# Transformer layers with attention, SwiGLU, gated convolution and routed experts

A Trainium2 kernel in raw Bass, and a series of changes to it. Each change is traced through the code, then its result is given.

The kernel runs 256 tokens of width 1024 through attention with a sink, a SwiGLU feed-forward block, a gated depthwise convolution and eight routed experts. Weights arrive as numbered panels in a seven-slot ring `raw`; the scalar engine rounds each into `w_hi`, the vector engine writes the remainder into `w_lo`, and the tensor engine multiplies in three passes. Both split buffers have three slots, and `hi_ready`, `lo_ready` and `panel_used` count panels in order, so each wait names a panel number. Activations are transposed on the tensor engine into PSUM and split in the same way, as in `xT_hi`/`xT_lo` and `hT_hi`/`hT_lo`. All ordering between engines is by hand-placed semaphore increments and waits.

## The inputs

The reference program's inputs, by name, type and shape:

~~~text
x: float32 [1, 256, 1024]
attn_w_qkv: float32 [1, 1024, 1536]
attn_sink: float32 [1, 16]
attn_w_o: float32 [1, 1024, 1024]
conv_pw1_w: float32 [1, 1024, 2048]
conv_pw1_b: float32 [1, 2048]
conv_dw_w: float32 [1, 31, 1024]
conv_dw_b: float32 [1, 1024]
conv_norm_g: float32 [1, 1024]
conv_norm_b: float32 [1, 1024]
conv_pw2_w: float32 [1, 1024, 1024]
conv_pw2_b: float32 [1, 1024]
ffn_w_gate: float32 [1, 1024, 3584]
ffn_w_up: float32 [1, 1024, 3584]
ffn_w_down: float32 [1, 3584, 1024]
moe_router: float32 [1, 1024, 8]
moe_w_gate: float32 [1, 8, 1024, 3584]
moe_w_up: float32 [1, 8, 1024, 3584]
moe_w_down: float32 [1, 8, 3584, 1024]
ln_mix_g: float32 [2, 1024]
ln_mix_b: float32 [2, 1024]
ln_ffn_g: float32 [2, 1024]
ln_ffn_b: float32 [2, 1024]
~~~

## The kernel

This version passes the check below. Parts that the changes do not touch are left out, as marked.

~~~python
from contextlib import ExitStack
import concourse.bass as bass
from concourse import mybir
import numpy as np
P = 128
D = 1024
T = 256
TT = T // P
KT = D // P
HEADS, KV, HD = 16, 4, 64
PAIRS = HEADS // 2
QT = PAIRS + KV // 2
TAPS, HALF_TAPS = 31, 15
FF = 3584
FB = FF // 512
EXPERTS = 8
BANK = 512
PANEL = 2048
RAW, SPLIT = 7, 3
PER_FFN = 6 * FB
LN_EPS = 1e-5
ALPHA = 4.0 ** 0.25
DVE_EARLY, DVE_LATE, POOL_TILE, PE_TILES = (0, 1, 2), (4,), 3, (5, 6, 7)
TAP_GROUP = 4
EARLY_TAPS = 10
N_QKV = 0
N_WO = N_QKV + 6
N_FFN = N_WO + 4
N_PW1 = N_FFN + PER_FFN
N_PW2 = N_PW1 + 8
N_MOE = N_PW2 + 4
C_ID, C_TRI, C_ONE, C_IOTA = 0, 128, 256, 384
C_MASK = C_IOTA + 256
C_COS = C_MASK + 512
C_SIN = C_COS + TT * 32
C_NSIN = C_SIN + TT * 32
C_END = C_NSIN + TT * 32
def build(nc, x, attn_w_qkv, attn_sink, attn_w_o, conv_pw1_w, conv_pw1_b, conv_dw_w, conv_dw_b,
# ... lines 39 to 43 left out
    ALU, ACT, AX = mybir.AluOpType, mybir.ActivationFunctionType, mybir.AxisListType
    ctx = ExitStack()
    def sb(name, shape, dt=fp32, where=ctx):
        return where.enter_context(nc.sbuf_tensor(name, shape, dt))
    def sem(name):
        return ctx.enter_context(nc.semaphore(name))
    with ctx:
# ... lines 51 to 53 left out
        X = sb("X", [P, TT, D])
# ... lines 55 to 64 left out
        psum = ctx.enter_context(nc.psum_tensor("psum", [P, 8, BANK], fp32))
# ... lines 66 to 122 left out
        combine = sb("combine", [P, TT, EXPERTS + 1])
        combine2 = sb("combine2", [P, TT, EXPERTS])
        chosen = sb("chosen", [P, TT, EXPERTS])
        chosen2 = sb("chosen2", [P, TT, EXPERTS])
        slot = sb("slot", [P, TT, EXPERTS + 1])
        two_tiles = sb("two_tiles", [1, EXPERTS], i32)
        landed = [sem(f"landed{i}") for i in range(RAW)]
        hi_ready = sem("hi_ready")
        lo_ready = sem("lo_ready")
        panel_used = sem("panel_used")
        x_in = [sem(f"x_in{half}") for half in range(2)]
        ident_in = sem("ident_in")
        consts_in = sem("consts_in")
# ... lines 136 to 145 left out
        rstd_ready = sem("rstd_ready")
        xT_psum, xT_hi_ready, xT_lo_ready = sem("xT_psum"), sem("xT_hi_ready"), sem("xT_lo_ready")
        rope_terms, rope_added, v_ready = sem("rope_terms"), sem("rope_added"), sem("v_ready")
        qkT_psum, qkT_act, qkT_dve = sem("qkT_psum"), sem("qkT_act"), sem("qkT_dve")
        scores, masked, maxed, exped = sem("scores"), sem("masked"), sem("maxed"), sem("exped")
        probs_ready = sem("probs_ready")
        pT_psum, pT_act = sem("pT_psum"), sem("pT_act")
        o_psum, o_hi, o_lo = sem("o_psum"), sem("o_hi"), sem("o_lo")
        silu_done, h_ready = sem("silu_done"), sem("h_ready")
        hT_psum, hT_hi_ready, hT_lo_ready = sem("hT_psum"), sem("hT_hi_ready"), sem("hT_lo_ready")
        pads_zero, conv_colsT, taps_ready = sem("pads_zero"), sem("conv_colsT"), sem("taps_ready")
        sig_done, glu_done = sem("sig_done"), sem("glu_done")
        diag_ready, diag_used = sem("diag_ready"), sem("diag_used")
        conv_act, conv_dve, conv_pool = sem("conv_act"), sem("conv_dve"), sem("conv_pool")
# ... lines 160 to 163 left out
        crstd_diag, crstd_psum = sem("crstd_diag"), sem("crstd_psum")
        act_out, z_hi, z_lo = sem("act_out"), sem("z_hi"), sem("z_lo")
        x_scaled = sem("x_scaled")
        logits_psum, gate_arg_ready, gate_exp_ready = sem("logits_psum"), sem("gate_arg_ready"), sem("gate_exp_ready")
# ... lines 168 to 181 left out
        def number_of(n0, per, e):
            return n0 if e is None else e * per + n0
        def number(n0, e):
            return number_of(n0, PER_FFN, e)
        def landed_at(n0, e):
            if n0 < N_MOE:
                return 16 * dmas_before[n0]
            return number_of(16 * (seen[n0 % RAW] + 1 + (n0 - N_MOE) // RAW), 16 * PER_FFN // RAW, e)
        def wide(w, half, c):
            return w[half * 512:half * 512 + 512, c * 512:c * 512 + 512].rearrange("(k p) n -> p k n", p=P)
        def tall(w, i):
            return w[i * 256:i * 256 + 256, :].rearrange("(k p) n -> p k n", p=P)
        def raw_as(n0, k):
            return raw[:, n0 % RAW, :].rearrange("p (k n) -> p k n", k=k)
# ... lines 196 to 205 left out
        FFN_AT = {what: k for k, what in enumerate(ffn_panels())}
        G_B, U_B, Y_B = (0, 1), (2, 3), ((4, 5), (6, 7))
        XT_BANK = (4, 4, 0, 4)
        def gather_bank(turn, i):
            return 2 * i if isinstance(turn, int) else (0, 0, 2, 2)[i]
        def bank(i, a=0, b=BANK):
            return psum[:, i, a:b]
        def heads_view(ap):
            return ap.rearrange("p (h s d) -> p h s d", s=2, d=HD // 2)
        def rope_table(col, tt, n):
            t = consts[:, col + tt * 32:col + tt * 32 + 32]
            return t.unsqueeze(1).unsqueeze(1).broadcast_to([P, n, 2, 32]) if col == C_COS else \
                t.unsqueeze(1).broadcast_to([P, n, 32])
# ... lines 219 to 221 left out
            def load(n0, e, dst_src):
                if n0 >= RAW:
                    sp.wait_ge(lo_ready, number(n0 - RAW + 1, e))
                for dst, src in dst_src:
                    sp.dma_start(dst, src).then_inc(landed[n0 % RAW], 16)
            def load_ffn(first, e, w_gate, w_up, w_down):
                for k, (kind, j, half) in enumerate(ffn_panels()):
                    if kind == "down":
                        src, dst = tall(w_down, 2 * j + half), raw_as(first + k, 2)
                    else:
                        src, dst = wide(w_gate if kind == "gate" else w_up, half, j), raw_as(first + k, 4)
                    load(first + k, e, [(dst, src)])
# ... lines 234 to 265 left out
        def _(pool):
            pool.dma_start(sink[:, :], attn_sink[0].partition_broadcast(P)).then_inc(sink_in, 16)
            def load_norm(i, g, b):
                if i:
                    pool.wait_ge(x_ready, 4 * i)
                pool.dma_start(ln_gb[:, 0, :], g.partition_broadcast(P)).then_inc(gb_in, 16)
                pool.dma_start(ln_gb[:, 1, :], b.partition_broadcast(P)).then_inc(gb_in, 16)
            load_norm(0, ln_mix_g[0], ln_mix_b[0])
            nc.gpsimd.memset(minus_half[:, :], -0.5).then_inc(half_set, 1)
            for c in range(3):
                for tt in range(TT):
# ... lines 277 to 282 left out
                    else:
                        a = a.rearrange("p (b g d) -> p b g d", b=2, d=HD)
                        b = b.rearrange("p (b g d) -> p b g d", b=2, d=HD)
                        o = roped[:, tt, 4 * c:4 * c + 4, :].rearrange("p g (b d) -> p b g d", b=2)
                    nc.gpsimd.tensor_tensor(o, a, b, ALU.add).then_inc(rope_added, 1)
            def root(i):
                pool.wait_ge(half_set, 1)
                for tt in range(TT):
                    pool.wait_ge(var_ready, 2 * i + tt + 1)
                    nc.gpsimd.tensor_tensor(rstd[:, tt:tt + 1], var_eps[:, tt:tt + 1],
                                            minus_half[:, tt:tt + 1], ALU.pow).then_inc(rstd_ready, 1)
            root(0)
            load_norm(1, ln_ffn_g[0], ln_ffn_b[0])
            nc.gpsimd.memset(glu[:, :, :], 0.0).then_inc(pads_zero, 1)
            nc.gpsimd.memset(tap_rows[:, :], 0.0).then_inc(pads_zero, 1)
            nc.gpsimd.memset(mean_w[:, :], 1.0 / D).then_inc(pads_zero, 1)
            pool.wait_ge(pads_zero, 2)
            pool.dma_start(tap_rows[0:TAPS, :], conv_dw_w[0]).then_inc(conv_in, 16)
# ... lines 301 to 307 left out
            pool.wait_ge(xT_psum, 12)
            nc.gpsimd.tensor_scalar(X[:, :, :], X[:, :, :], ALPHA, None, ALU.mult).then_inc(x_scaled, 1)
            pool.wait_ge(x_scaled, 1)
            pool.wait_ge(conv_in, 96)
            for tt in range(TT):
                nc.gpsimd.tensor_tensor(X[:, tt, :], X[:, tt, :], pw2_b[:, :], ALU.add).then_inc(x_scaled, 1)
            m = POOL_TILE
            pool.wait_ge(taps_ready, 2)
            pool.wait_ge(glu_done, 4)
            nc.gpsimd.tensor_scalar(cv[:, m, :], glu[:, m, 0:T], taps[:, m, 0:1], conv_cols[:, 16 + m:17 + m],
                                    ALU.mult, ALU.add).then_inc(conv_pool, 1)
            with pool.Fori(1, TAPS) as tap:
# ... lines 320 to 323 left out
                pool.wait_ge(pool_term_ready, tap)
                nc.gpsimd.tensor_tensor(cv[:, m, :], cv[:, m, :], pool_term[:, :], ALU.add).then_inc(conv_pool, 1)
            pool.wait_ge(cvar_ready, 1)
            nc.gpsimd.tensor_tensor(cv_rstd[:, :], cv_var[:, :], minus_half[:, :], ALU.pow).then_inc(crstd_ready, 1)
            root(2)
            load_norm(3, ln_ffn_g[1], ln_ffn_b[1])
            nc.gpsimd.memset(ye_hi[:, :, :].bitcast(fp32), 0.0).then_inc(ye_hi_ready, 1)
            nc.gpsimd.memset(ye_lo[:, :, :].bitcast(fp32), 0.0).then_inc(ye_lo_ready, 1)
            nc.gpsimd.memset(pickT[:, :, :].bitcast(fp32), 0.0).then_inc(pickT_ready, 1)
            nc.gpsimd.memset(slot[:, :, :], -1.0).then_inc(moe_zero, 1)
            nc.gpsimd.memset(combine[:, :, :], 0.0).then_inc(moe_zero, 1)
            pool.wait_ge(logits_psum, 1)
            nc.gpsimd.tensor_scalar(y_acc[:, :, :], X[:, :, :], ALPHA, None, ALU.mult).then_inc(y_added, 1)
            root(3)
        @block.scalar
        def _(act):
            def round_panel(n0, e=None):
                act.wait_ge(landed[n0 % RAW], landed_at(n0, e))
                if n0 >= SPLIT:
                    act.wait_ge(panel_used, number(n0 - SPLIT + 1, e))
                nc.scalar.activation(w_hi[:, n0 % SPLIT, :], raw[:, n0 % RAW, :], ACT.Copy).then_inc(hi_ready, 1)
            def round_xT(r):
                for b in range(4):
                    act.wait_ge(xT_psum, 4 * r + b + 1)
                    nc.scalar.activation(xT_hi[:, 2 * b:2 * b + 2, :].rearrange("p k t -> p (k t)"),
                                         bank(XT_BANK[r] + b),
                                         ACT.Copy).then_inc(xT_hi_ready, 1)
            round_xT(0)
            for n in range(6):
                round_panel(n)
            for tt in range(TT):
                act.wait_ge(rope_terms, 5 + tt)
                nc.scalar.activation(v[:, tt, :], bank(4 + tt, 256), ACT.Copy).then_inc(v_ready, 1)
            round_panel(N_WO)
            for b in (0, 2, 4):
                act.wait_ge(qkT_psum, b + 1)
                nc.scalar.activation(qkT[:, 2 * b:2 * b + 2, :].rearrange("p k t -> p (k t)"), bank(b),
                                     ACT.Copy).then_inc(qkT_act, 1)
            round_panel(N_WO + 1)
            round_panel(N_WO + 2)
            for s in range(PAIRS + 2):
                if s < PAIRS:
                    k = s % 3
                    act.wait_ge(maxed, s + 1)
                    if s >= 3:
                        act.wait_ge(probs_ready, s - 2)
# ... lines 370 to 372 left out
                    nc.scalar.activation(sink_exp[:, k, :], sink_arg[:, k, :], ACT.Exp).then_inc(exped, 1)
                if 1 <= s < PAIRS + 1:
                    j = s - 1
                    act.wait_ge(pT_psum, j + 1)
                    if j >= 2:
                        act.wait_ge(o_psum, j - 1)
                    nc.scalar.activation(pT[:, j % 2, :, :, :].rearrange("p b k t -> p b (k t)"), psum[:, 4:6, :],
                                         ACT.Copy).then_inc(pT_act, 1)
                if s >= 2:
                    j = s - 2
                    act.wait_ge(o_psum, j + 1)
                    nc.scalar.activation(xT_hi[:, j, :], bank(6 + j % 2, 0, T), ACT.Copy).then_inc(o_hi, 1)
            round_panel(N_WO + 3)
            round_panel(N_FFN)
            round_xT(1)
            def swiglu(first, e, nt, q0):
                def q(j):
                    return number_of(q0 + j, FB, e)
                def panel(kind, j, half):
                    if e is None and kind == "gate" and j == 0 and half == 0:
                        return
                    round_panel(first + FFN_AT[kind, j, half], e)
                def round_hT(j):
                    act.wait_ge(hT_psum, q(j) + 1)
                    nc.scalar.activation(hT_hi[:, 0:nt].rearrange("p t k n -> p t (k n)"), psum[:, 2:2 + nt, :],
                                         ACT.Copy).then_inc(hT_hi_ready, 1)
                for j in range(FB):
                    if j or e is None:
                        panel("gate", j, 0)
                        panel("gate", j, 1)
                    if j:
                        round_hT(j - 1)
                    panel("up", j, 0)
                    panel("up", j, 1)
                    act.wait_ge(panel_used, number(first + FFN_AT["gate", j, 1] + 1, e))
                    if e is not None or j:
                        act.wait_ge(h_ready, q(j))
                    nc.scalar.activation(h_silu[:, 0:nt, :], psum[:, 0:nt, :], ACT.Silu).then_inc(silu_done, 1)
                    if e is not None and j == 1:
                        act.wait_ge(pickT_psum, e + 1)
                        nc.scalar.activation(pickT[:, :, :].rearrange("p s t -> p (s t)"), bank(4),
                                             ACT.Copy).then_inc(pickT_ready, 1)
                    if j:
                        panel("down", j - 1, 0)
# ... lines 417 to 424 left out
                if e is not None:
# ... lines 426 to 430 left out
                    nc.scalar.activation(ye_hi[:, 0:nt, :].rearrange("p s (k n) -> p (s k) n", k=2),
                                         psum[:, 4:4 + 2 * nt, :], ACT.Copy).then_inc(ye_hi_ready, 1)
            def copy_gathered(turn, i):
                act.wait_ge(xg_psum, turn * 4 + (i + 1))
                nc.scalar.activation(xg_hi[:, 2 * i:2 * i + 2, :].rearrange("p k t -> p (k t)"),
                                     bank(gather_bank(turn, i)),
                                     ACT.Copy).then_inc(xg_hi_ready, 1)
            swiglu(N_FFN, None, TT, 0)
            round_panel(N_PW1)
            act.wait_ge(conv_colsT, 1)
            nc.scalar.activation(conv_cols[:, :], bank(0, 0, 40), ACT.Copy).then_inc(taps_ready, 1)
            nc.scalar.activation(taps[:, :, :].rearrange("p k t -> p (k t)"), bank(1, 0, KT * 32),
                                 ACT.Copy).then_inc(taps_ready, 1)
            round_panel(N_PW1 + 1)
            round_xT(2)
            act.wait_ge(taps_ready, 2)
            for n in range(N_PW1 + 2, N_PW1 + 8):
                round_panel(n)
                if n in (N_PW1 + 2, N_PW1 + 6):
                    c = (n - N_PW1) // 4
                    act.wait_ge(panel_used, n)
                    if c:
                        act.wait_ge(glu_done, 4)
                    for m in range(4):
                        col = 8 + 4 * c + m
                        nc.scalar.activation(sig[:, m, :], bank(4 + m, 0, T), ACT.Sigmoid,
                                             bias=conv_cols[:, col:col + 1]).then_inc(sig_done, 1)
            for t, m in enumerate(PE_TILES):
                def diagonal(i, tap, group):
                    if t or group is not None:
                        before = (32 * t if group is None else group * TAP_GROUP + 32 * t) + i + 1 - TAP_GROUP
                        act.wait_ge(diag_used, before)
                    nc.scalar.activation(diag[:, i, :], ident, ACT.Copy, scale=tap).then_inc(diag_ready, 1)
                for i in range(TAP_GROUP):
                    diagonal(i, taps[:, m, i:i + 1], None)
                with act.Fori(1, 32 // TAP_GROUP) as group:
                    for i in range(TAP_GROUP):
                        diagonal(i, taps[:, m, bass.ds(group * TAP_GROUP + i, 1)], group)
            for t, m in enumerate(PE_TILES):
                act.wait_ge(diag_used, 32 * (t + 1))
                nc.scalar.activation(cv[:, m, :], bank(t, 0, T), ACT.Identity,
                                     bias=conv_cols[:, 16 + m:17 + m]).then_inc(conv_act, 1)
            for i in range(2):
                act.wait_ge(centred, i + 1)
                nc.scalar.activation(cv_sq[:, 4 * i:4 * i + 4, :], cv[:, 4 * i:4 * i + 4, :],
                                     ACT.Square).then_inc(squared, 1)
            for n in range(N_PW2, N_PW2 + 3):
                round_panel(n)
            for i in range(4):
                act.wait_ge(scaled, i + 1)
                for m in (2 * i, 2 * i + 1):
                    nc.scalar.activation(cv_sq[:, m, :], cv[:, m, :], ACT.Silu, scale=conv_cols[:, 24 + m:25 + m],
                                         bias=conv_cols[:, 32 + m:33 + m]).then_inc(act_out, 1)
                act.wait_ge(act_out, 2 * i + 2)
                nc.scalar.activation(xT_hi[:, 2 * i:2 * i + 2, :], cv_sq[:, 2 * i:2 * i + 2, :], ACT.Copy).then_inc(z_hi, 1)
            round_panel(N_PW2 + 3)
            round_panel(N_MOE)
            round_panel(N_MOE + 1)
            for b in (0, 2):
                act.wait_ge(xT_psum, 12 + b + 1)
                nc.scalar.activation(router_x[:, 2 * b:2 * b + 2, :].rearrange("p k t -> p (k t)"), bank(4 + b),
                                     ACT.Copy).then_inc(rx_act, 1)
            act.wait_ge(x_ready, 12)
            nc.scalar.activation(xT_hi[:, :, :].rearrange("p k t -> p (k t)"), X[:, :, :].rearrange("p t d -> p (t d)"),
                                 ACT.Copy).then_inc(x_hi_ready, 1)
            act.wait_ge(gate_arg_ready, 1)
            nc.scalar.activation(gate_exp[:, :], gate_arg[:, :], ACT.Exp).then_inc(gate_exp_ready, 1)
            act.wait_ge(moe_zero, 2)
            for i in range(4):
                copy_gathered(0, i)
            act.wait_ge(routed, 1)
            with act.Fori(0, EXPERTS) as e:
                both_tiles = act.value_load(two_tiles[0:1, bass.ds(e, 1)], min_val=0, max_val=1)
                with act.If(both_tiles > 0):
                    swiglu(N_MOE, e, TT, FB)
                with act.Else():
                    swiglu(N_MOE, e, 1, FB)
        @block.vector
        def _(dve):
            steps = [0]
            def step(ins):
                steps[0] += 1
                ins.then_inc(dve_done, 1)
                dve.wait_ge(dve_done, steps[0])
            def rest_panel(n0, e=None):
                dve.wait_ge(hi_ready, number(n0 + 1, e))
                if n0 >= SPLIT:
                    dve.wait_ge(panel_used, number(n0 - SPLIT + 1, e))
                nc.vector.tensor_tensor(w_lo[:, n0 % SPLIT, :], raw[:, n0 % RAW, :],
                                        w_hi[:, n0 % SPLIT, :].bitcast(fp32), ALU.subtract).then_inc(lo_ready, 1)
            def rest_xT(r):
                for b in range(4):
                    dve.wait_ge(xT_hi_ready, 4 * r + b + 1)
                    d = slice(2 * b, 2 * b + 2)
                    nc.vector.tensor_tensor(xT_lo[:, d, :].rearrange("p k t -> p (k t)"), bank(XT_BANK[r] + b),
                                            xT_hi[:, d, :].rearrange("p k t -> p (k t)").bitcast(fp32),
                                            ALU.subtract).then_inc(xT_lo_ready, 1)
# ... lines 528 to 539 left out
                    nc.vector.tensor_tensor(heads_view(rope_cos[:, i % 2, 0:n * HD]), src,
                                            rope_table(C_COS, tt, n), ALU.mult)
                    dst = heads_view(rope_sin[:, i % 2, 0:n * HD])
                    nc.vector.tensor_tensor(dst[:, :, 0, :], src[:, :, 1, :], rope_table(C_NSIN, tt, n), ALU.mult)
                    nc.vector.tensor_tensor(dst[:, :, 1, :], src[:, :, 0, :], rope_table(C_SIN, tt, n),
                                            ALU.mult).then_inc(rope_terms, 1)
            for b in (1, 3):
                dve.wait_ge(qkT_psum, b + 1)
                nc.vector.tensor_copy(qkT[:, 2 * b:2 * b + 2, :].rearrange("p k t -> p (k t)"),
                                      bank(b)).then_inc(qkT_dve, 1)
            rest_panel(N_WO)
            dve.wait_ge(sink_in, 16)
            step(nc.vector.tensor_scalar(neg_sink[:, :], sink[:, :], -1.0, None, ALU.mult))
            mask = consts[:, C_MASK:C_MASK + 512].unsqueeze(1).broadcast_to([P, 2, 512])
            for s in range(PAIRS + 3):
                if s < PAIRS:
                    k = s % 3
                    dve.wait_ge(scores, s + 1)
                    if s >= 3:
                        dve.wait_ge(pT_psum, s - 2)
                    for b in range(2):
                        nc.vector.scalar_tensor_tensor(
# ... lines 562 to 622 left out
            def summed(i, panels):
                return lambda tt, k: dve.wait_ge(panel_used, panels) if tt and k else \
                    dve.wait_ge(half_summed, 3 * i + 2 * tt + k + 1)
            layer_norm(0, lambda tt, k: bank(2 * tt + k), ALPHA, summed(0, N_WO + 4))
            rest_xT(1)
            def swiglu(first, e, nt, q0):
                def q(j):
                    return number_of(q0 + j, FB, e)
                def panel(kind, j, half):
                    if e is None and kind == "gate" and j == 0 and half == 0:
                        return
                    rest_panel(first + FFN_AT[kind, j, half], e)
                def rest_hT(j):
                    dve.wait_ge(hT_hi_ready, q(j) + 1)
                    flat = lambda t: t[:, 0:nt].rearrange("p t k n -> p t (k n)")
                    nc.vector.tensor_tensor(flat(hT_lo), psum[:, 2:2 + nt, :], flat(hT_hi).bitcast(fp32),
                                            ALU.subtract).then_inc(hT_lo_ready, 1)
                for j in range(FB):
# ... lines 641 to 643 left out
                    if j:
                        rest_hT(j - 1)
                    if e is not None and j == 1:
                        add_scattered(e, 0)
                    panel("up", j, 0)
                    if e is not None and j == 1:
                        add_scattered(e, 1)
                    panel("up", j, 1)
                    if e is not None and j == 2:
                        dve.wait_ge(pickT_psum, e + 1)
                        one_hot(bass.ds(e + 1, 1))
                    if j:
                        panel("down", j - 1, 0)
                        panel("down", j - 1, 1)
                    dve.wait_ge(panel_used, number(first + FFN_AT["up", j, 1] + 1, e))
                    dve.wait_ge(silu_done, q(j) + 1)
                    if e is not None or j:
                        dve.wait_ge(hT_psum, q(j))
                    nc.vector.tensor_tensor(h[:, 0:nt, :], h_silu[:, 0:nt, :], psum[:, 2:2 + nt, :],
                                            ALU.mult).then_inc(h_ready, 1)
                if e is not None:
                    copy_gathered(e + 1, 0)
                panel("down", FB - 1, 0)
                rest_hT(FB - 1)
                if e is not None:
                    copy_gathered(e + 1, 1)
                panel("down", FB - 1, 1)
                if e is not None:
                    rest_panel(first + PER_FFN, e)
                    copy_gathered(e + 1, 2)
                    rest_panel(first + PER_FFN + 1, e)
                    copy_gathered(e + 1, 3)
                    dve.wait_ge(ye_hi_ready, e + 2)
# ... lines 677 to 679 left out
            def copy_gathered(turn, i):
                dve.wait_ge(xg_psum, turn * 4 + (i + 1))
                nc.vector.tensor_copy(xg_lo[:, 2 * i:2 * i + 2, :].rearrange("p k t -> p (k t)"),
                                      bank(gather_bank(turn, i) + 1)).then_inc(xg_lo_ready, 1)
            def one_hot(e):
                for tt in range(TT):
                    last = nc.vector.tensor_scalar(pick[:, tt, :], consts[:, C_IOTA:C_IOTA + T], slot[:, tt, e], None,
                                                   ALU.is_equal)
                last.then_inc(pick_ready, 1)
            def add_scattered(e, tt):
                dve.wait_ge(scattered, e * 2 + (tt + 1))
                for k in range(2):
                    s = slice(512 * k, 512 * k + 512)
                    gate = combine[:, tt, e:e + 1] if e is EXPERTS else combine[:, tt, bass.ds(e, 1)]
                    dve.wait_ge(y_added, e * 4 + 1)
                    nc.vector.scalar_tensor_tensor(y_acc[:, tt, s], bank(4 + 2 * tt + k), gate, y_acc[:, tt, s],
                                                   ALU.mult, ALU.add).then_inc(y_added, 1)
# ... lines 697 to 703 left out
            def gated(c):
                dve.wait_ge(panel_used, N_PW1 + 4 * c + 4)
                for m in range(4):
                    col = 4 * c + m
                    dve.wait_ge(sig_done, col + 1)
                    nc.vector.scalar_tensor_tensor(glu[:, col, HALF_TAPS:HALF_TAPS + T], bank(m, 0, T),
                                                   conv_cols[:, col:col + 1], sig[:, m, :], ALU.add,
                                                   ALU.mult).then_inc(glu_done, 1)
            def convolve(first_tap, taps_end):
                n = len(DVE_EARLY)
# ... lines 714 to 727 left out
            rest_panel(N_PW1 + 6)
            dve.wait_ge(glu_done, 4)
            convolve(0, 4)
            rest_panel(N_PW1 + 7)
            convolve(4, EARLY_TAPS)
            gated(1)
            dve.wait_ge(glu_done, 8)
            (late,) = DVE_LATE
            n_early = len(DVE_EARLY)
# ... lines 737 to 750 left out
            for tap in range(done, TAPS):
                own, first = (tap - done) % 2, tap - done == 1
                target = late_sum[:, :] if own else cv[:, late, :]
                if first:
                    ins = nc.vector.tensor_scalar(target, glu[:, late, tap:tap + T], taps[:, late, tap:tap + 1], None,
                                                  ALU.mult)
                else:
                    dve.wait_ge(conv_late, tap - 1 if tap > done else tap)
                    ins = nc.vector.scalar_tensor_tensor(target, glu[:, late, tap:tap + T], taps[:, late, tap:tap + 1],
                                                         target, ALU.mult, ALU.add)
                ins.then_inc(conv_late, 1)
            dve.wait_ge(conv_late, TAPS)
            nc.vector.tensor_tensor(cv[:, late, :], cv[:, late, :], late_sum[:, :], ALU.add).then_inc(conv_late, 1)
            by_token = lambda b, n: bank(b, 0, T).unsqueeze(1).broadcast_to([P, n, T])
            halves = [slice(4 * i, 4 * i + 4) for i in range(2)]
            quarters = [slice(2 * i, 2 * i + 2) for i in range(4)]
            dve.wait_ge(mean_psum, 1)
            for m in halves:
                nc.vector.tensor_tensor(cv[:, m, :], cv[:, m, :], by_token(4, 4), ALU.subtract).then_inc(centred, 1)
            rest_panel(N_PW2)
            rest_panel(N_PW2 + 1)
            dve.wait_ge(cvar_psum, 1)
            nc.vector.tensor_scalar(cv_var[:, :], psum[:, 5:8:2, 0], LN_EPS, None, ALU.add).then_inc(cvar_ready, 1)
            dve.wait_ge(crstd_ready, 1)
            for tt in range(TT):
                nc.vector.tensor_scalar(diag[:, tt, :], ident, cv_rstd[:, tt:tt + 1], None,
                                        ALU.mult).then_inc(crstd_diag, 1)
            dve.wait_ge(crstd_psum, 1)
            for m in quarters:
                nc.vector.tensor_tensor(cv[:, m, :], cv[:, m, :], by_token(6, 2), ALU.mult).then_inc(scaled, 1)
            for i, m in enumerate(quarters):
                dve.wait_ge(z_hi, i + 1)
                nc.vector.tensor_tensor(xT_lo[:, m, :], cv_sq[:, m, :], xT_hi[:, m, :].bitcast(fp32),
                                        ALU.subtract).then_inc(z_lo, 1)
            rest_panel(N_PW2 + 2)
# ... lines 786 to 806 left out
                                    ALU.subtract).then_inc(gate_arg_ready, 1)
            iota8 = consts[:, C_IOTA:C_IOTA + EXPERTS]
            for tt in range(TT):
                step(nc.vector.tensor_scalar(chosen2[:, tt, :], iota8, top_idx_f[:, tt, 1:2], None, ALU.is_equal))
                step(nc.vector.scalar_tensor_tensor(chosen[:, tt, :], iota8, top_idx_f[:, tt, 0:1], chosen2[:, tt, :],
                                                    ALU.is_equal, ALU.add))
            dve.wait_ge(moe_zero, 2)
            nc.vector.memset(combine[:, :, 0:1], 0.0).then_inc(chosen_ready, 1)
            dve.wait_ge(gate_exp_ready, 1)
            step(nc.vector.tensor_scalar(gate_arg[:, :], gate_exp[:, :], 1.0, None, ALU.add))
            step(nc.vector.reciprocal(gates[:, :, 0], gate_arg[:, :]))
            step(nc.vector.tensor_tensor(gates[:, :, 1], gates[:, :, 0], gate_exp[:, :], ALU.mult))
            for tt in range(TT):
# ... lines 820 to 846 left out
        def _(pe):
            def three_passes(o, st, mv, start, stop):
                nc.tensor.matmul(o, st[0], mv[0], start=start, stop=False)
                nc.tensor.matmul(o, st[0], mv[1], start=False, stop=False)
                return nc.tensor.matmul(o, st[1], mv[0], start=False, stop=stop)
            def both(hi, lo, *at):
                return hi[at], lo[at]
            def panel(n0, a, b):
                return w_hi[:, n0 % SPLIT, a:b], w_lo[:, n0 % SPLIT, a:b]
            def wide_panel(n0, e, half, banks, lhs):
                pe.wait_ge(lo_ready, number(n0 + 1, e))
                for tt, b in enumerate(banks):
                    for kk in range(4):
                        last = three_passes(bank(b), lhs(4 * half + kk, tt), panel(n0, 512 * kk, 512 * kk + 512),
                                            half == 0 and kk == 0, half == 1 and kk == 3)
                return last.then_inc(panel_used, 1)
# ... lines 863 to 871 left out
            def tall_panel(n0, e, banks, lhs, start, stop=False):
                pe.wait_ge(lo_ready, number(n0 + 1, e))
                for tt, pair in enumerate(banks):
                    last = tall_tile(n0, tt, pair, lhs, start, stop)
                return last[1].then_inc(panel_used, 1)
            def last_tall_panels(n0, banks, lhs0, lhs1):
                for tt, pair in enumerate(banks):
                    if tt == 0:
                        pe.wait_ge(lo_ready, n0 + 1)
                    first = tall_tile(n0, tt, pair, lhs0, False, False)
                    if tt == 0:
                        pe.wait_ge(lo_ready, n0 + 2)
                        for half in tall_tile(n0 + 1, tt, pair, lhs1, False, True):
                            half.then_inc(half_summed, 1)
                first[1].then_inc(panel_used, 1)
                half0, half1 = tall_tile(n0 + 1, tt, pair, lhs1, False, True)
                half0.then_inc(half_summed, 1)
                half1.then_inc(panel_used, 1)
            def x_cols(kt, tt):
                at = (slice(None), kt, slice(tt * P, tt * P + P))
                return xT_hi[at], xT_lo[at]
            def transpose_x(r):
                def put(kt, tt):
                    at = (kt % 2) * T + tt * P
                    return nc.tensor.transpose(bank(XT_BANK[r] + kt // 2, at, at + P), X[:, tt, kt * P:kt * P + P],
                                               ident)
# ... lines 898 to 911 left out
            def wait_xT(r, half):
                pe.wait_ge(xT_lo_ready, 4 * r + 2 + 2 * half)
# ... lines 914 to 929 left out
            for s in range(PAIRS + 3):
# ... lines 931 to 940 left out
                if 2 <= s < PAIRS + 2:
                    j = s - 2
                    pe.wait_ge(probs_ready, j + 1)
                    if j:
                        pe.wait_ge(pT_act, j)
                    for b in range(2):
                        for kt in range(TT):
                            for qb in range(TT):
                                at = kt * T + qb * P
                                last = nc.tensor.transpose(bank(4 + b, at, at + P),
                                                           probs[:, j % 3, 2 * b + qb, kt * P:kt * P + P], ident)
                    last.then_inc(pT_psum, 1)
                if s >= 3:
                    j = s - 3
                    pe.wait_ge(pT_act, j + 1)
                    if j >= 2:
                        pe.wait_ge(o_lo, j - 1)
# ... lines 958 to 971 left out
            def swiglu(first, e, nt, q0, lhs):
                gb, ub, yb = G_B[:nt], U_B[:nt], Y_B[:nt]
                def q(j):
                    return number_of(q0 + j, FB, e)
                def hidden(half):
                    return lambda kk, tt: (hT_hi[:, tt, 2 * half + kk, :], hT_lo[:, tt, 2 * half + kk, :])
                def down(j, half):
                    if half == 0:
                        pe.wait_ge(hT_lo_ready, q(j) + 1)
                    tall_panel(first + FFN_AT["down", j, half], e, yb, hidden(half), j == 0 and half == 0,
                               j == FB - 1 and half == 1)
                for j in range(FB):
# ... lines 984 to 993 left out
                    if e is not None and j == 1:
# ... lines 995 to 999 left out
                        last.then_inc(pickT_psum, 1)
                    if e is not None or j:
                        pe.wait_ge(hT_lo_ready, q(j))
                    for half in range(2):
                        wide_panel(first + FFN_AT["up", j, half], e, half, ub, lhs)
                    if e is not None and j == 1:
                        pe.wait_ge(pickT_ready, e + 2)
                        pe.wait_ge(y_added, e * 4 + 5)
                    if j:
                        down(j - 1, 0)
                        if last_block:
                            pe.wait_ge(silu_done, q(j) + 1)
                            gather(e + 1, 0)
                        down(j - 1, 1)
                    if e is not None and j == 0:
                        pe.wait_ge(ye_lo_ready, e + 1)
                        pe.wait_ge(pickT_ready, e + 1)
                        scatter()
                    pe.wait_ge(h_ready, q(j) + 1)
                    for tt in range(nt):
                        for kk in range(4):
                            last = nc.tensor.transpose(bank(ub[tt], kk * P, kk * P + P), h[:, tt, kk * P:kk * P + P],
                                                       ident)
                    last.then_inc(hT_psum, 1)
                if e is None:
                    pe.wait_ge(hT_lo_ready, FB)
                    last_tall_panels(first + PER_FFN - 2, yb, hidden(0), hidden(1))
                    return
                gather(e + 1, 1)
                down(FB - 1, 0)
                gather(e + 1, 2)
                down(FB - 1, 1)
                gather(e + 1, 3)
            def gather(turn, i):
                if isinstance(turn, int):
                    pe.wait_ge(pick_ready, 1)
                elif i:
                    pe.wait_ge(xg_hi_ready, turn * 4 + i)
                    pe.wait_ge(xg_lo_ready, turn * 4 + i)
                else:
                    pe.wait_ge(pick_ready, turn + 1)
                for b, part in enumerate((xT_hi, xT_lo)):
                    rows = part[:, :, :].rearrange("p k t -> p (k t)")
                    for kk in range(2):
                        for tt in range(TT):
                            at = tt * D + (2 * i + kk) * P
                            last = nc.tensor.matmul(bank(gather_bank(turn, i) + b, kk * T, kk * T + T),
                                                    rows[:, at:at + P], pick[:, tt, :],
                                                    start=tt == 0, stop=tt == 1)
                last.then_inc(xg_psum, 1)
# ... lines 1050 to 1068 left out
            for i in range(4):
# ... lines 1070 to 1072 left out
                if i == 3:
                    pe.wait_ge(glu_done, 4)
                for half in range(2):
                    wait_xT(2, half)
                    n0 = N_PW1 + 2 * i + half
                    pe.wait_ge(lo_ready, n0 + 1)
                    for m, b in enumerate(banks):
                        for kk in range(4):
                            at = 512 * kk + P * m
                            kt = 4 * half + kk
                            last = three_passes(bank(b, 0, T), panel(n0, at, at + P),
                                                (xT_hi[:, kt, :], xT_lo[:, kt, :]),
                                                half == 0 and kk == 0, half == 1 and kk == 3)
                    last.then_inc(panel_used, 1)
            pe.wait_ge(sig_done, 8)
            pe.wait_ge(glu_done, 8)
            for t, m in enumerate(PE_TILES):
                for i in range(TAP_GROUP):
                    pe.wait_ge(diag_ready, 32 * t + i + 1)
                    nc.tensor.matmul(bank(t, 0, T), diag[:, i, :], glu[:, m, i:i + T], start=i == 0,
                                     stop=False, skip_group_check=True).then_inc(diag_used, 1)
                with pe.Fori(1, 32 // TAP_GROUP) as group:
                    for i in range(TAP_GROUP):
                        pe.wait_ge(diag_ready, group * TAP_GROUP + (32 * t + i + 1))
                        last = nc.tensor.matmul(bank(t, 0, T), diag[:, i, :],
                                                glu[:, m, bass.ds(group * TAP_GROUP + i, T)], start=False,
                                                stop=False, skip_group_check=True)
                        last.then_inc(diag_used, 1)
            tiles = DVE_EARLY + (POOL_TILE,) + PE_TILES + DVE_LATE
            for k, m in enumerate(tiles):
                if m in PE_TILES:
# ... lines 1104 to 1142 left out
            nc.tensor.matmul(bank(4, 0, EXPERTS), ones, chosen[:, 0, :], start=True, stop=False)
            nc.tensor.matmul(bank(4, 0, EXPERTS), ones, chosen[:, 1, :], start=False, stop=True).then_inc(slot_psum, 1)
            pe.wait_ge(routed, 1)
            def g_cols(kt, tt):
                at = (slice(None), kt, slice(tt * P, tt * P + P))
                return xg_hi[at], xg_lo[at]
# ... lines 1149 to 1161 left out
_INS = ['x', 'attn_w_qkv', 'attn_sink', 'attn_w_o', 'conv_pw1_w', 'conv_pw1_b', 'conv_dw_w', 'conv_dw_b',
# ... lines 1163 to 1182 left out
def kernel(**inputs):
# ... lines 1184 to 1187 left out
    for name in _INS:
        a = np.ascontiguousarray(inputs[name])
        arrays[f"in_{name}_dram"] = a
        args.append(nc.dram_tensor(f"in_{name}_dram", a.shape, mybir.dt.from_np(a.dtype), kind="ExternalInput").ap())
    c = shape_constants()
    arrays["shape_consts_dram"] = c
    args.append(nc.dram_tensor("shape_consts_dram", c.shape, mybir.dt.float32, kind="ExternalInput").ap())
    args.append(nc.dram_tensor("out_0_dram", (1, T, D), mybir.dt.float32, kind="ExternalOutput").ap())
# ... lines 1196 to 1199 left out
~~~

## The check

Each version is built for the chip and then run in the instruction-level simulator with its race detector on. The run must end, and the outputs must be finite and agree with the reference within bounds. A version can fail by a data race (a PSUM bank conflict among them), a semaphore race, a deadlock, NaN or inf, wrong values, a read of memory that it has not written, or a refusal by the build. The simulator fills memory that was never written with NaN and refuses most reads of bytes that still belong to an earlier tile.

## Change 1, to the kernel above

~~~diff
--- before.py
+++ after.py
@@ -376,7 +376,7 @@
                     act.wait_ge(pT_psum, j + 1)
                     if j >= 2:
                         act.wait_ge(o_psum, j - 1)
-                    nc.scalar.activation(pT[:, j % 2, :, :, :].rearrange("p b k t -> p b (k t)"), psum[:, 4:6, :],
+                    nc.scalar.activation(pT[:, j % 2, 0, :, :].rearrange("p k t -> p (k t)"), bank(4),
                                          ACT.Copy).then_inc(pT_act, 1)
                 if s >= 2:
                     j = s - 2
~~~

The change narrows the scalar engine's copy into `pT` from both halves, out of banks 4 and 5, to half 0 out of `bank(4)`, with the same `pT_act` increment. Two things are to be checked: whether `pT[:, j % 2, 1, :, :]` is written before the tensor engine reads it, and whether `pT_act` still covers every read of bank 5 before the next transposes overwrite it.

`pT` has two slots, `j % 2`, and each slot holds one half per head of a pair. The tensor engine transposes `probs[:, j % 3, 2 * b + qb, kt * P:kt * P + P]` into `bank(4 + b, at, at + P)` for both values of `b`, so the second head lies in bank 5. The scalar copy is the one printed writer of `pT`, and it now writes only `pT[:, j % 2, 0, :, :]` from `bank(4)`.

At `s = 3` the tensor engine passes `pe.wait_ge(pT_act, j + 1)` and forms the output of pair 0. That output fills `bank(6 + j % 2, 0, T)`, which is copied whole into `xT_hi[:, j, :]`: 128 rows, two heads of `HD` = 64. The product needs both halves, and half 1 of slot 0 has never been written. The read meets uninitialised memory.

Transposes for a later pair wait for `pT_act` to reach `j`. The remaining copy reads bank 4 under that count, and the copy no longer reads bank 5, so this place raises no hazard.

Verdict: it reads memory that it has not written, or goes out of bounds.

Result: the version read memory that it had not written, or went out of bounds.

~~~text
RuntimeError: Attempt to read data for sbuf tensor pT (id: 28) accessed memory that's uninitialized
~~~

## Change 2, to the kernel above

~~~diff
--- before.py
+++ after.py
@@ -1010,7 +1010,8 @@
                         if last_block:
                             pe.wait_ge(silu_done, q(j) + 1)
                             gather(e + 1, 0)
-                        down(j - 1, 1)
+                        if j < FB - 1:
+                            down(j - 1, 1)
                     if e is not None and j == 0:
                         pe.wait_ge(ye_lo_ready, e + 1)
                         pe.wait_ge(pickT_ready, e + 1)
~~~

The change makes the tensor engine call `down(j - 1, 1)` only when `j < FB - 1`, so the last pass of the block loop omits it. Two things are to be checked: whether `panel_used` still reaches every count that later waits name, and whether the `Y_B` banks still accumulate the product of every half of every hidden block.

Each call of `tall_panel` or `wide_panel` adds one to `panel_used`, and `last_tall_panels` adds two. The attention panels bring the count to `N_WO + 4` = 10, and the shared block's `PER_FFN` = 42 panels should bring it to 52. Without `down(5, 1)` it stops at 51.

`last_tall_panels` signals three output pieces by `half_summed` and the fourth only by `panel_used`; `summed` waits for that piece with `dve.wait_ge(panel_used, panels)`. For this block that count is 52, so the vector engine cannot normalise the last piece. The tensor engine's next increments are in the convolution's panel loop, behind `wait_xT(2, half)`, which needs the transposes of the normalised `X`. Each engine waits for the other. The shortfall is permanent in any case: `gated(1)` asks for `N_PW1` + 8 = 60, while 51 plus eight panels is 59, and the tensor engine then stands at `pe.wait_ge(glu_done, 8)`.

The `Y_B` banks also lack half 1 of block 5. That error raises nothing by itself, and the run stops before any output could show it.

Verdict: it deadlocks.

Result: the version deadlocked.

~~~text
DeadlockException: Deadlock detected!
simulate(): machine quiescent with 33 timeline(s) still parked — deadlock:
  core 0 I-174: parked on SemWait { wait: SyncWait { sync_type: semaphore, id: 108, ant_name: Some("lo_ready"), wait_mode: sem_ge_imm, wait_value: Some(54), wait_reg: None }, receive_overhead_ns: 0 }
  core 0 I-2287: parked on SemWait { wait: SyncWait { sync_type: semaphore, id: 109, ant_name: Some("panel_used"), wait_mode: sem_ge_imm, wait_value: Some(52), wait_reg: None }, receive_overhead_ns: 7 }
  core 0 I-2289: parked on DeviceAcquire { device: Engine { engine: DVE, component: WAIT_STAGE }, role: OTHER, parts: DeviceParts { mask: 65535, mode: 0 } }
  core 0 I-2291: parked on DeviceAcquire { device: Engine { engine: DVE, component: WAIT_STAGE }, role: OTHER, parts: DeviceParts { mask: 65535, mode: 0 } }
[cut]
~~~

## Change 3, to the kernel above

~~~diff
--- before.py
+++ after.py
@@ -126,6 +126,7 @@
         chosen2 = sb("chosen2", [P, TT, EXPERTS])
         slot = sb("slot", [P, TT, EXPERTS + 1])
         two_tiles = sb("two_tiles", [1, EXPERTS], i32)
+        table_probe = sb("table_probe", [P, 1])
         landed = [sem(f"landed{i}") for i in range(RAW)]
         hi_ready = sem("hi_ready")
         lo_ready = sem("lo_ready")
@@ -331,6 +332,7 @@
             nc.gpsimd.memset(ye_lo[:, :, :].bitcast(fp32), 0.0).then_inc(ye_lo_ready, 1)
             nc.gpsimd.memset(pickT[:, :, :].bitcast(fp32), 0.0).then_inc(pickT_ready, 1)
             nc.gpsimd.memset(slot[:, :, :], -1.0).then_inc(moe_zero, 1)
+            nc.gpsimd.memset(table_probe[:, :], 0.0).then_inc(moe_zero, 1)
             nc.gpsimd.memset(combine[:, :, :], 0.0).then_inc(moe_zero, 1)
             pool.wait_ge(logits_psum, 1)
             nc.gpsimd.tensor_scalar(y_acc[:, :, :], X[:, :, :], ALPHA, None, ALU.mult).then_inc(y_added, 1)
@@ -396,6 +398,8 @@
                     act.wait_ge(hT_psum, q(j) + 1)
                     nc.scalar.activation(hT_hi[:, 0:nt].rearrange("p t k n -> p t (k n)"), psum[:, 2:2 + nt, :],
                                          ACT.Copy).then_inc(hT_hi_ready, 1)
+                if e is not None:
+                    nc.scalar.activation(table_probe[:, :], table_probe[:, :], ACT.Silu)
                 for j in range(FB):
                     if j or e is None:
                         panel("gate", j, 0)
@@ -466,9 +470,11 @@
                 with act.Fori(1, 32 // TAP_GROUP) as group:
                     for i in range(TAP_GROUP):
                         diagonal(i, taps[:, m, bass.ds(group * TAP_GROUP + i, 1)], group)
+                if t < 2:
+                    round_panel(N_PW2 + t)
             for t, m in enumerate(PE_TILES):
                 act.wait_ge(diag_used, 32 * (t + 1))
-                nc.scalar.activation(cv[:, m, :], bank(t, 0, T), ACT.Identity,
+                nc.scalar.activation(cv[:, m, :], bank(5 + t, 0, T), ACT.Identity,
                                      bias=conv_cols[:, 16 + m:17 + m]).then_inc(conv_act, 1)
             for i in range(2):
                 act.wait_ge(centred, i + 1)
@@ -476,13 +482,13 @@
                                      ACT.Square).then_inc(squared, 1)
             for n in range(N_PW2, N_PW2 + 3):
                 round_panel(n)
-            for i in range(4):
+            for i in range(2):
                 act.wait_ge(scaled, i + 1)
-                for m in (2 * i, 2 * i + 1):
+                for m in range(4 * i, 4 * i + 4):
                     nc.scalar.activation(cv_sq[:, m, :], cv[:, m, :], ACT.Silu, scale=conv_cols[:, 24 + m:25 + m],
                                          bias=conv_cols[:, 32 + m:33 + m]).then_inc(act_out, 1)
-                act.wait_ge(act_out, 2 * i + 2)
-                nc.scalar.activation(xT_hi[:, 2 * i:2 * i + 2, :], cv_sq[:, 2 * i:2 * i + 2, :], ACT.Copy).then_inc(z_hi, 1)
+                act.wait_ge(act_out, 4 * i + 4)
+                nc.scalar.activation(xT_hi[:, 4 * i:4 * i + 4, :], cv_sq[:, 4 * i:4 * i + 4, :], ACT.Copy).then_inc(z_hi, 1)
             round_panel(N_PW2 + 3)
             round_panel(N_MOE)
             round_panel(N_MOE + 1)
@@ -543,11 +549,11 @@
                     nc.vector.tensor_tensor(dst[:, :, 0, :], src[:, :, 1, :], rope_table(C_NSIN, tt, n), ALU.mult)
                     nc.vector.tensor_tensor(dst[:, :, 1, :], src[:, :, 0, :], rope_table(C_SIN, tt, n),
                                             ALU.mult).then_inc(rope_terms, 1)
+            rest_panel(N_WO)
             for b in (1, 3):
                 dve.wait_ge(qkT_psum, b + 1)
                 nc.vector.tensor_copy(qkT[:, 2 * b:2 * b + 2, :].rearrange("p k t -> p (k t)"),
                                       bank(b)).then_inc(qkT_dve, 1)
-            rest_panel(N_WO)
             dve.wait_ge(sink_in, 16)
             step(nc.vector.tensor_scalar(neg_sink[:, :], sink[:, :], -1.0, None, ALU.mult))
             mask = consts[:, C_MASK:C_MASK + 512].unsqueeze(1).broadcast_to([P, 2, 512])
@@ -764,11 +770,11 @@
             by_token = lambda b, n: bank(b, 0, T).unsqueeze(1).broadcast_to([P, n, T])
             halves = [slice(4 * i, 4 * i + 4) for i in range(2)]
             quarters = [slice(2 * i, 2 * i + 2) for i in range(4)]
+            rest_panel(N_PW2)
+            rest_panel(N_PW2 + 1)
             dve.wait_ge(mean_psum, 1)
             for m in halves:
                 nc.vector.tensor_tensor(cv[:, m, :], cv[:, m, :], by_token(4, 4), ALU.subtract).then_inc(centred, 1)
-            rest_panel(N_PW2)
-            rest_panel(N_PW2 + 1)
             dve.wait_ge(cvar_psum, 1)
             nc.vector.tensor_scalar(cv_var[:, :], psum[:, 5:8:2, 0], LN_EPS, None, ALU.add).then_inc(cvar_ready, 1)
             dve.wait_ge(crstd_ready, 1)
@@ -810,7 +816,7 @@
                 step(nc.vector.tensor_scalar(chosen2[:, tt, :], iota8, top_idx_f[:, tt, 1:2], None, ALU.is_equal))
                 step(nc.vector.scalar_tensor_tensor(chosen[:, tt, :], iota8, top_idx_f[:, tt, 0:1], chosen2[:, tt, :],
                                                     ALU.is_equal, ALU.add))
-            dve.wait_ge(moe_zero, 2)
+            dve.wait_ge(moe_zero, 3)
             nc.vector.memset(combine[:, :, 0:1], 0.0).then_inc(chosen_ready, 1)
             dve.wait_ge(gate_exp_ready, 1)
             step(nc.vector.tensor_scalar(gate_arg[:, :], gate_exp[:, :], 1.0, None, ALU.add))
@@ -1085,16 +1091,16 @@
                                                 half == 0 and kk == 0, half == 1 and kk == 3)
                     last.then_inc(panel_used, 1)
             pe.wait_ge(sig_done, 8)
-            pe.wait_ge(glu_done, 8)
             for t, m in enumerate(PE_TILES):
+                pe.wait_ge(glu_done, m + 1)
                 for i in range(TAP_GROUP):
                     pe.wait_ge(diag_ready, 32 * t + i + 1)
-                    nc.tensor.matmul(bank(t, 0, T), diag[:, i, :], glu[:, m, i:i + T], start=i == 0,
+                    nc.tensor.matmul(bank(5 + t, 0, T), diag[:, i, :], glu[:, m, i:i + T], start=i == 0,
                                      stop=False, skip_group_check=True).then_inc(diag_used, 1)
                 with pe.Fori(1, 32 // TAP_GROUP) as group:
                     for i in range(TAP_GROUP):
                         pe.wait_ge(diag_ready, group * TAP_GROUP + (32 * t + i + 1))
-                        last = nc.tensor.matmul(bank(t, 0, T), diag[:, i, :],
+                        last = nc.tensor.matmul(bank(5 + t, 0, T), diag[:, i, :],
                                                 glu[:, m, bass.ds(group * TAP_GROUP + i, T)], start=False,
                                                 stop=False, skip_group_check=True)
                         last.then_inc(diag_used, 1)
~~~

The change adds a `table_probe` Silu, moves the tap sums to `bank(5 + t)`, adds `round_panel(N_PW2 + t)` calls among the diagonals, reorders `rest_panel` calls, and runs the scalar Silu stage in two halves. Two things are to be checked: whether the `scaled` and `z_hi` counts match between the scalar halves and vector `quarters`, and whether `hi_ready` counts each panel exactly once.

The vector engine increments `scaled` once per entry of `quarters`, four times in all. The scalar loop now waits for 1 and then reads `cv` tiles 0 to 3, though the first quarter covers only 0 and 1. It gives `z_hi` two increments, while the vector engine waits for 4. Both faults stand behind the panel loop in the scalar queue, a strict FIFO, so what happens there comes first.

Panels `N_PW2` = 60 and 61 are rounded among the diagonals, and `for n in range(N_PW2, N_PW2 + 3):` rounds them again, so `hi_ready` counts them twice. Panel 60 occupies `raw` slot 60 % 7 = 4. The load of panel 67 writes that slot after `lo_ready` reaches 67 - 7 + 1 = 61, which the one `rest_panel(N_PW2)` provides.

That `rest_panel` now precedes the `centred` increments, and the second rounding stands behind `act.wait_ge(centred, i + 1)`. So the load is already released when slot 4 is read again. The rounding's `landed` wait names panel 60's count, long reached, so nothing orders its read of `raw` against the incoming write: a data race.

Verdict: it fails with a data race.

Result: the version failed with a data race.

~~~text
RaceCondition: Single-core race (core 0)
READ(raw) without proper synchronization with prior op WRITE(raw) that updates landed4 to 160, but this READ only waited on landed4 >= 144. The prior op is SDMA packets on HWDGE queue of SP (qSPDynamicHW) engines 0,1,2,3,4,5,6,7,8,9,10,11,12,13,14,15 (#75 on engine 0).
Prior Instruction I-211 :  SP DMACopy wait:S[lo_ready]>=R[SP_tmp_208] out=[dt.float32@raw_set+8192:[[14336, 128], [512, 4], [1, 512]], R64[SP_bcreg0_lo:SP_bcreg0_hi]] in=[dt.float32@in_moe_w_up_dram_set:R[SP_tmp_201][[3584, 128], [458752, 4], [1, 512]], R64[SP_bcreg0_lo:SP_bcreg0_hi]] queue=qSPDynamicHW mode=Copy oob_is_err=True cce_op=AluOpType.bypass single_packet=False ant_dge_precooked=True  update:S[landed4]+=16
[cut]
~~~
